# A change to a kernel

A Trainium2 kernel in Tile. Each change is traced through the code before it is run; then its result is given, and at the end why.

## The inputs

From the reference program:

~~~python
D_MODEL = 1024
BATCH = 1
SEQ = 512
DEPTH = 1
N_MEM = 256
D_MIX = D_MODEL
D_SGU = D_MIX // 2
D_ATT = D_MIX - D_SGU
SGU_GROUPS = 8
SGU_GROUP_DIM = D_SGU // SGU_GROUPS
CHUNK = 128
N_HEADS = 8
HEAD_DIM = D_ATT // N_HEADS
DILATED_CONFIGS = ((128, 1), (512, 4), (2048, 16))
ROPE_THETA = 500000.0
ROPE_DIM = HEAD_DIM // 4
X_HEADS = 4
X_HEAD_DIM = D_MODEL // X_HEADS
D_FF = 2816
D_IN = 2 * D_SGU + 3 * D_ATT
NORM_EPS = 1e-6
LN_EPS = 1e-5
MAX_POS_OFFSET = 4096
kernel_name = "hybrid_sgu_dilated_attn_macaron_layer"
F32 = jnp.float32
_drawn_inputs = setup_inputs
def setup_inputs(seed: int = 0) -> dict:
    key = jax.random.key(seed)
    ks = jax.random.split(key, 32)
    def w(k, shape, fan_in):
        return jax.random.normal(k, shape, F32) * (fan_in ** -0.5)
    def gain(k, shape):
        return 1.0 + 0.02 * jax.random.normal(k, shape, F32)
    L = DEPTH
    x = jax.random.normal(ks[0], (BATCH, SEQ, D_MODEL), F32)
    mem = jax.random.normal(ks[1], (BATCH, N_MEM, D_MODEL), F32)
    start = jax.random.randint(ks[2], (BATCH, 1), 0, MAX_POS_OFFSET, dtype=jnp.int32)
    positions = (start + jnp.arange(SEQ, dtype=jnp.int32)[None, :]).astype(jnp.int32)
    return {
        "x": x,
        "mem": mem,
        "positions": positions,
        "ffn1_norm": gain(ks[3], (L, D_MODEL)),
        "ffn1_w_gate": w(ks[4], (L, D_MODEL, D_FF), D_MODEL),
        "ffn1_w_up": w(ks[5], (L, D_MODEL, D_FF), D_MODEL),
        "ffn1_w_down": w(ks[6], (L, D_FF, D_MODEL), D_FF),
        "mix_norm": gain(ks[7], (L, D_MODEL)),
        "w_in": w(ks[8], (L, D_MODEL, D_IN), D_MODEL),
        "sgu_ln_g": gain(ks[9], (L, D_SGU)),
        "sgu_ln_b": 0.02 * jax.random.normal(ks[10], (L, D_SGU), F32),
        "sgu_w_s": w(ks[11], (L, SGU_GROUPS, CHUNK, CHUNK), CHUNK),
        "sgu_b_s": 1.0 + 0.1 * jax.random.normal(ks[12], (L, SGU_GROUPS, CHUNK), F32),
        "out_norm_a": gain(ks[13], (L, D_SGU)),
        "out_norm_b": gain(ks[14], (L, D_ATT)),
        "w_out": w(ks[15], (L, D_MIX, D_MODEL), D_MIX),
        "cross_norm": gain(ks[16], (L, D_MODEL)),
        "mem_norm": gain(ks[17], (L, D_MODEL)),
        "cross_wq": w(ks[18], (L, D_MODEL, D_MODEL), D_MODEL),
        "cross_wk": w(ks[19], (L, D_MODEL, D_MODEL), D_MODEL),
        "cross_wv": w(ks[20], (L, D_MODEL, D_MODEL), D_MODEL),
        "cross_wo": w(ks[21], (L, D_MODEL, D_MODEL), D_MODEL),
        "ffn2_norm": gain(ks[22], (L, D_MODEL)),
        "ffn2_w_gate": w(ks[23], (L, D_MODEL, D_FF), D_MODEL),
        "ffn2_w_up": w(ks[24], (L, D_MODEL, D_FF), D_MODEL),
        "ffn2_w_down": w(ks[25], (L, D_FF, D_MODEL), D_FF),
        "final_norm": gain(ks[26], (D_MODEL,)),
    }
def setup_inputs(seed=0):
    import zlib
    import numpy as np
    out = dict(_drawn_inputs(seed))
    spreads = {}
    factors = {'ffn1_norm': 5.747,
     'mix_norm': 2.769,
     'sgu_ln_g': 8.0,
     'sgu_ln_b': 8.0,
     'out_norm_a': 5.725,
     'out_norm_b': 6.082,
     'cross_norm': 8.0,
     'mem_norm': 8.0,
     'ffn2_norm': 8.0,
     'final_norm': 2.802}
    for name, (base, spread) in spreads.items():
        noise = np.random.default_rng([zlib.crc32(name.encode()), seed]).standard_normal(out[name].shape)
        drawn = base * np.exp(spread * noise) if base else spread * noise
        out[name] = __import__('jax').numpy.asarray(drawn.astype(out[name].dtype))
    for name, factor in factors.items():
        out[name] = (out[name] * factor).astype(out[name].dtype)
    return out
~~~

## The kernel

This version passes the check below. Parts that the changes do not touch are left out, as marked.

~~~python
import numpy as np
import concourse.bacc as _bacc
import concourse.bass as bass
import concourse.tile as tile
from concourse import mybir
from concourse.bass_utils import run_bass_kernel_spmd
F32 = mybir.dt.float32
F32R = mybir.dt.float32r
I32 = mybir.dt.int32
AF = mybir.ActivationFunctionType
ALU = mybir.AluOpType
AX = mybir.AxisListType
P = 128
S = 512
D = 1024
KD = D // P
FF = 2816
NF = FF // P
NCHUNK = 2
CF = NF // NCHUNK
NM = 256
NT = S // P
ATT_SCALE = 0.125
# ... lines 24 to 29 stand in the diff
C_ID, C_MASK, C_TRI, C_FREQ = 0, 128, 640, 768
NCONST = 776
def body(tc, I, out):
    nc = tc.nc
    from contextlib import ExitStack
    ctx = ExitStack()
    with ctx:
        base = ctx.enter_context(tc.tile_pool(name="base", bufs=1))
        hp = ctx.enter_context(tc.tile_pool(name="hp", bufs=40))
        wp = ctx.enter_context(tc.tile_pool(name="wp", bufs=3))
        sm = ctx.enter_context(tc.tile_pool(name="sm", bufs=4))
        pacc = ctx.enter_context(tc.tile_pool(name="pacc", bufs=4, space=bass.MemoryType.PSUM))
        paux = ctx.enter_context(tc.tile_pool(name="paux", bufs=4, space=bass.MemoryType.PSUM))
        gains = base.tile([P, NG], F32, name="gains")
        const = base.tile([P, NCONST], F32, name="const")
        ones = base.tile([P, P], F32, name="ones")
        X = [base.tile([P, S], F32, name=f"x{d}") for d in range(KD)]
        nc.sync.dma_start(gains, I["gains"])
        nc.vector.memset(ones, 1.0)
        ident = const[:, C_ID:C_ID + P]
        def gcol(off, k):
            return gains[:, off + k:off + k + 1]
        def acc_tile():
            return pacc.tile([P, S], F32, name="acc", tag="acc")
        def aux_tile():
            return paux.tile([P, S], F32, name="aux", tag="aux")
        def h_tile(n):
            return hp.tile([P, S], F32R, name=n, tag="h")
        def f32(ap):
            return ap.bitcast(F32)
        def load_weight(src, shape):
            raw = wp.tile([P] + shape, F32, name="wraw", tag="wraw")
            nc.sync.dma_start(raw, src)
            hi = wp.tile([P] + shape, F32R, name="whi", tag="whi")
            nc.scalar.activation(hi, raw, AF.Copy)
            lo = wp.tile([P] + shape, F32R, name="wlo", tag="wlo")
            nc.vector.tensor_sub(lo, raw, f32(hi))
            return hi, lo
        def mm3(ps, a, b, ia, ib, start, stop):
            aH, aL = a[0][ia], a[1][ia]
            bH, bL = b[0][ib], b[1][ib]
            nc.tensor.matmul(ps, lhsT=aH, rhs=bH, start=start, stop=False)
            nc.tensor.matmul(ps, lhsT=aH, rhs=bL, start=False, stop=False)
            nc.tensor.matmul(ps, lhsT=aL, rhs=bH, start=False, stop=stop)
        def rsqrt_cols(ms, n, mul, eps, name):
            v = sm.tile([P, n], F32, name=name + "v", tag="nv")
            nc.vector.tensor_scalar(v, ms, mul, eps, op0=ALU.mult, op1=ALU.add)
            yi = sm.tile([P, n], I32, name=name + "y", tag=name, bufs=2)
            nc.vector.tensor_scalar(yi, v.bitcast(I32), -0.5, 1597463007.0,
                                    op0=ALU.mult, op1=ALU.add)
            y = yi.bitcast(F32)
            t = sm.tile([P, n], F32, name=name + "t", tag="nt")
            for _ in range(3):
                nc.vector.tensor_mul(t, y, y)
                nc.vector.scalar_tensor_tensor(t, t, -0.5, v, op0=ALU.mult, op1=ALU.mult)
                nc.vector.scalar_tensor_tensor(y, t, 1.5, y, op0=ALU.add, op1=ALU.mult)
            return y
# ... lines 87 to 95 stand in the diff
                    nc.scalar.activation(sq, src, AF.Square)
                    nc.gpsimd.tensor_add(self.acc, self.acc, sq)
                self.cnt += 1
            def column(self, dim, name="rcol"):
                nt = self.n // P
                ps = aux_tile()
                for t in range(nt):
                    nc.tensor.matmul(ps[:, t:t + 1], lhsT=self.acc[:, t * P:(t + 1) * P],
                                     rhs=ones[:, 0:1], start=True, stop=True)
                return rsqrt_cols(ps[:, :nt], nt, 1.0 / dim, NORM_EPS, name)
            def rows(self, col, tag="R"):
                nt = self.n // P
                dg = self.pool.tile([P, self.n], F32, name="dg", tag="sq", bufs=2)
                for t in range(nt):
                    nc.vector.tensor_scalar_mul(dg[:, t * P:(t + 1) * P], ident, col[:, t:t + 1])
                ps = aux_tile()
                nc.tensor.matmul(ps[:, :self.n], lhsT=ones, rhs=dg, start=True, stop=True)
                R = self.pool.tile([P, self.n], F32, name="R", tag=tag, bufs=1)
                nc.scalar.activation(R, ps[:, :self.n], AF.Copy)
                return R
        class Norm:
            def __init__(self, off):
# ... lines 118 to 139 stand in the diff
                        f = c * CF + j
                        ps = []
                        for src in (gate, up):
                            w = load_weight(src[f], [KD, P])
                            acc = acc_tile()
# ... lines 145 to 150 stand in the diff
                        nc.scalar.activation(s, gp, AF.Silu)
                        u = fp.tile([P, S], F32, name="u", tag="u")
                        nc.vector.tensor_mul(u, ps[1], R)
                        nc.vector.tensor_mul(u, s, u)
                        hH = fp.tile([P, S], F32R, name="hidH", tag="hidH", bufs=13)
                        hL = fp.tile([P, S], F32R, name="hidL", tag="hidL", bufs=13)
                        split_evac(hH, hL, u)
                        hid[0].append(hH)
                        hid[1].append(hL)
                    for d in range(KD):
                        acc = acc_tile()
                        for j0, j1 in ((0, 6), (6, CF)):
                            w = load_weight(down[c, d, :, j0:j1, :], [j1 - j0, P])
                            for j in range(j0, j1):
                                mm3(acc, w, hid, (slice(None), j - j0), j, j == 0, j == CF - 1)
                        nc.vector.scalar_tensor_tensor(X[d], acc, 0.5, X[d],
                                                       op0=ALU.mult, op1=ALU.add)
                        if c == NCHUNK - 1:
                            nxt.add(d)
        def rotary_tables(pool):
            pi = pool.tile([P, NT], I32, name="pos_i")
            nc.sync.dma_start(pi, I["pos"])
            pf = pool.tile([P, NT], F32, name="pos_f")
            nc.vector.tensor_copy(pf, pi)
            freq = const[:, C_FREQ:C_FREQ + 8]
# ... lines 176 to 188 left out
            for c in (c1, c2, c3):
                nc.vector.scalar_tensor_tensor(ang, kk, -c, ang, op0=ALU.mult, op1=ALU.add)
            lim = float(np.nextafter(np.float32(np.pi), np.float32(0)))
            nc.vector.tensor_scalar(ang, ang, lim, -lim, op0=ALU.min, op1=ALU.max)
            cs = pool.tile([P, 2, NT, 16], F32, name="cs")
            half = pool.tile(shp, F32, name="half")
            nc.scalar.activation(half, ang, AF.Sin, scale=0.5)
            nc.vector.tensor_mul(half, half, half)
            for r in range(2):
                nc.vector.tensor_scalar(cs[:, 0, :, r * 8:r * 8 + 8], half, -2.0, 1.0,
                                        op0=ALU.mult, op1=ALU.add)
                nc.scalar.activation(cs[:, 1, :, r * 8:r * 8 + 8], ang, AF.Sin)
            return cs
        def z_block(norm, blk, evac):
            h = (norm.H, norm.L)
            acc = [acc_tile() for _ in range(NT)]
            for kk in range(4):
                w = load_weight(I["w_in"][blk, kk], [2, S])
                for t in range(NT):
                    for k2 in range(2):
                        k = 2 * kk + k2
                        ts = slice(t * P, (t + 1) * P)
                        mm3(acc[t], h_sl(h, k, ts), w, slice(None), (slice(None), k2),
                            k == 0, k == KD - 1)
            for t in range(NT):
# ... lines 214 to 225 stand in the diff
                nc.sync.dma_start(wsr, I["w_s"])
                tri = const[:, C_TRI:C_TRI + P]
                nc.gpsimd.tensor_mul(wsr, wsr, tri[:, None, :].to_broadcast([P, 8, P]))
                ws = (mp.tile([P, 8, P], F32R, name="wsH", tag="t4", bufs=4),
                      mp.tile([P, 8, P], F32R, name="wsL", tag="t4", bufs=4))
                split_evac(ws[0], ws[1], wsr)
                U = mp.tile([P, NT, S], F32, name="U", tag="t8", bufs=4)
                V = mp.tile([P, NT, S], F32, name="V", tag="t8", bufs=4)
                def gelu_to(dst):
                    def evac(t, acc):
                        nc.scalar.activation(dst[:, t], acc, AF.Gelu, scale=col[:, t:t + 1])
                    return evac
                z_block(norm, 0, gelu_to(U))
                z_block(norm, 1, gelu_to(V))
                qk = {}
                ident_b = ident
                def qk_evac(t, acc):
                    x = mp.tile([P, S], F32, name="qk", tag="qk", bufs=4)
                    nc.scalar.activation(x, acc, AF.Copy, scale=col[:, t:t + 1])
                    xv = x.rearrange("p (h e) -> p h e", h=8)
                    c16 = cs[:, 0, t, None, :].to_broadcast([P, 8, 16])
                    s16 = cs[:, 1, t, None, :].to_broadcast([P, 8, 16])
                    a = mp.tile([P, 8, 16], F32, name="ra", tag="ra", bufs=2)
                    b = mp.tile([P, 8, 16], F32, name="rb", tag="rb", bufs=2)
# ... lines 250 to 254 left out
                qT, kT = {}, {}
                def qk_transpose(b):
                    for m in range(4):
                        ps = aux_tile()
                        for t in range(NT):
                            nc.tensor.transpose(ps[:, t * P:(t + 1) * P],
                                                qk[t][:, m * P:(m + 1) * P], ident_b)
                        hi, lo = h_tile("qkH"), h_tile("qkL")
                        split_evac(hi, lo, ps)
                        (qT if m < 2 else kT)[2 * b + m % 2] = (hi, lo)
                vH = [h_tile("vH") for _ in range(NT)]
                vL = [h_tile("vL") for _ in range(NT)]
                def v_evac(t, acc):
                    r = col[:, t:t + 1]
                    nc.scalar.activation(vH[t], acc, AF.Copy, scale=r)
# ... lines 270 to 277 stand in the diff
                      mp.tile([P, NT, S], F32R, name="vnL", tag="t8", bufs=4))
                for t in range(NT):
                    vt = V[:, t].rearrange("p (g c) -> p g c", g=8)
# ... lines 281 to 287 stand in the diff
                rs = rsqrt_cols(var.rearrange("p t g -> p (t g)"), NT * 8, 1.0 / 64, LN_EPS, "lnr")
                for t in range(NT):
                    vt = V[:, t].rearrange("p (g c) -> p g c", g=8)
                    r = rs[:, t * 8:(t + 1) * 8]
                    nc.vector.tensor_mul(vt, vt, r[:, :, None].to_broadcast(hshape))
                    nc.gpsimd.tensor_mul(V[:, t], V[:, t], lng)
                    nc.gpsimd.tensor_add(V[:, t], V[:, t], lnb)
                    split_evac(vn[0][:, t], vn[1][:, t], V[:, t])
                for g in range(0, 8, 2):
                    ps = aux_tile().rearrange("p (a t c) -> p a t c", a=2, t=NT)
                    for a in range(2):
                        cs_ = slice((g + a) * 64, (g + a + 1) * 64)
                        mm3(ps[:, a], ws, (vn[0][:, :, cs_], vn[1][:, :, cs_]),
                            (slice(None), g + a), slice(None), True, True)
                        nc.vector.scalar_tensor_tensor(U[:, :, cs_], ps[:, a],
                                                       gcol(G_BS, g + a), U[:, :, cs_],
# ... lines 304 to 438 stand in the diff
                nrs = sm.tile([P, NT], F32, name="nrs16", tag="nrs16", bufs=1)
# ... lines 440 to 507 stand in the diff
        for d in range(KD):
            nc.vector.scalar_tensor_tensor(X[d], X[d], gcol(G_FIN, d), R,
                                           op0=ALU.mult, op1=ALU.mult)
            nc.sync.dma_start(out[d], X[d])
def _constants():
    c = np.zeros((P, NCONST), np.float32)
    c[:, C_ID:C_ID + P] = np.eye(P, dtype=np.float32)
    dist = 384 + np.arange(P)[:, None] - np.arange(S)[None, :]
    m = ((dist >= 0) & (dist <= 128)).astype(np.int64)
    m += (dist >= 0) & (dist % 4 == 0)
    m += (dist >= 0) & (dist % 16 == 0)
    c[:, C_MASK:C_MASK + S] = np.where(m > 0, np.log(np.maximum(m, 1)) / ATT_SCALE, -1e30)
    c[:, C_TRI:C_TRI + P] = np.triu(np.ones((P, P), np.float32))
    c[:, C_FREQ:C_FREQ + 8] = np.power(500000.0, -2.0 * np.arange(8) / 16)
# ... lines 522 to 524 left out
def _by_out_tile(w):
    K, N = w.shape
    return np.ascontiguousarray(w.reshape(K // P, P, N // P, P).transpose(2, 1, 0, 3))
def _by_out_block(w):
    K, N = w.shape
    return np.ascontiguousarray(w.reshape(4, 2, P, N // S, S).transpose(3, 0, 2, 1, 4))
def _down(w):
    return np.ascontiguousarray(w.reshape(NCHUNK, CF, P, KD, P).transpose(0, 3, 2, 1, 4))
def pack(x, mem, positions, ffn1_norm, ffn1_w_gate, ffn1_w_up, ffn1_w_down,
         mix_norm, w_in, sgu_ln_g, sgu_ln_b, sgu_w_s, sgu_b_s,
         out_norm_a, out_norm_b, w_out, cross_norm, mem_norm,
# ... lines 536 to 556 left out
        "w_out": _by_out_tile(np.asarray(w_out[0])),
        "wq": _by_out_tile(np.asarray(cross_wq[0])),
        "wk": _by_out_tile(np.asarray(cross_wk[0])),
        "wv": _by_out_block(np.asarray(cross_wv[0])),
        "wo": _by_out_tile(np.asarray(cross_wo[0])),
# ... lines 562 to 578 left out
~~~

## The check

Each version is built for the chip and then run in the instruction-level simulator with its race detector on. The run must end, and the outputs must be finite and agree with the reference within bounds. A version can fail by a data race, a semaphore race, a deadlock, NaN or inf, wrong values, a read of memory that it has not written, or a refusal by the build. The simulator fills memory that was never written with NaN and refuses most reads of bytes that still belong to an earlier tile. Tile gives a tile its slot at its first write; tiles of one tag take their slots in the order in which the code first writes them, while other ready work may be reordered; a deadlock over slots is found when the kernel is built.

## Change 1, to the kernel above

~~~diff
--- before.py
+++ after.py
@@ -24,6 +24,8 @@
 X_SCALE = 0.0625
 LN_EPS = 1e-5
 NORM_EPS = 1e-6
+LAG = 3
+SB = 6
 G_FFN1, G_MIX, G_CROSS, G_MEM, G_FFN2, G_FIN, G_OA, G_OB, G_BS = (
     0, 8, 16, 24, 32, 40, 48, 52, 56)
 NG = 64
@@ -87,9 +89,9 @@
         class Stats:
             def __init__(self, pool, n=S):
                 self.pool, self.n, self.cnt = pool, n, 0
-                self.acc = pool.tile([P, n], F32, name="sqacc", tag="sqacc", bufs=1)
             def add(self, src):
                 if self.cnt == 0:
+                    self.acc = self.pool.tile([P, self.n], F32, name="sqacc", tag="sqacc", bufs=1)
                     nc.scalar.activation(self.acc, src, AF.Square)
                 else:
                     sq = self.pool.tile([P, self.n], F32, name="sq", tag="sq", bufs=2)
@@ -118,22 +120,25 @@
                 self.off = off
                 self.H, self.L = [None] * KD, [None] * KD
                 self.stats = Stats(base)
+            def split(self, d):
+                g = gcol(self.off, d)
+                self.H[d], self.L[d] = h_tile("hH"), h_tile("hL")
+                nc.scalar.activation(self.H[d], X[d], AF.Copy, scale=g)
+                nc.vector.scalar_tensor_tensor(self.L[d], X[d], g, f32(self.H[d]),
+                                               op0=ALU.mult, op1=ALU.subtract)
+            def square(self, d):
+                self.stats.add(X[d])
             def add(self, d):
                 if self.off is not None:
-                    g = gcol(self.off, d)
-                    self.H[d], self.L[d] = h_tile("hH"), h_tile("hL")
-                    nc.scalar.activation(self.H[d], X[d], AF.Copy, scale=g)
-                    nc.vector.scalar_tensor_tensor(self.L[d], X[d], g, f32(self.H[d]),
-                                                   op0=ALU.mult, op1=ALU.subtract)
-                self.stats.add(X[d])
+                    self.split(d)
+                self.square(d)
         def split_evac(hi, lo, src):
             nc.scalar.activation(hi, src, AF.Copy)
             nc.vector.tensor_sub(lo, src, f32(hi))
         def ffn(norm, gate, up, down, nxt):
             h = (norm.H, norm.L)
             with tc.tile_pool(name="ffn", bufs=2) as fp:
-                col = norm.stats.column(D)
-                R = norm.stats.rows(col)
+                R = None
                 for c in range(NCHUNK):
                     hid = ([], [])
                     for j in range(CF):
@@ -145,6 +150,11 @@
                             for k in range(KD):
                                 mm3(acc, w, h, (slice(None), k), k, k == 0, k == KD - 1)
                             ps.append(acc)
+                        if R is None:
+                            if not norm.stats.cnt:
+                                for d in range(KD):
+                                    norm.square(d)
+                            R = norm.stats.rows(norm.stats.column(D))
                         gp = fp.tile([P, S], F32, name="gp", tag="gp")
                         nc.vector.tensor_mul(gp, ps[0], R)
                         s = fp.tile([P, S], F32, name="s", tag="s")
@@ -214,12 +224,12 @@
                 evac(t, acc[t])
         def h_sl(h, k, ts):
             return h[0][k][:, ts], h[1][k][:, ts]
-        def mixers(norm, cs, nxt):
+        def mixers(norm, cs):
             col = norm.stats.column(D)
             hshape = [P, 8, 64]
             with tc.tile_pool(name="mix", bufs=1) as mp:
-                lng = mp.tile([P, S], F32, name="lng", tag="s2", bufs=4)
-                lnb = mp.tile([P, S], F32, name="lnb", tag="s2", bufs=4)
+                lng = mp.tile([P, S], F32, name="lng", tag="s2", bufs=SB)
+                lnb = mp.tile([P, S], F32, name="lnb", tag="s2", bufs=SB)
                 nc.sync.dma_start(lng, I["ln"][0:1, :].to_broadcast([P, S]))
                 nc.sync.dma_start(lnb, I["ln"][1:2, :].to_broadcast([P, S]))
                 wsr = wp.tile([P, 8, P], F32, name="wsr", tag="wraw")
@@ -270,8 +280,9 @@
                     nc.vector.scalar_tensor_tensor(vL[t], acc, r, f32(vH[t]),
                                                    op0=ALU.mult, op1=ALU.subtract)
                 z_block(norm, 2, qk_evac)
+                z_block(norm, 3, v_evac)
                 qk_transpose(0)
-                z_block(norm, 3, v_evac)
+                z_block(norm, 4, qk_evac)
                 mu = mp.tile([P, NT, 8], F32, name="mu")
                 var = mp.tile([P, NT, 8], F32, name="var")
                 vn = (mp.tile([P, NT, S], F32R, name="vnH", tag="t8", bufs=4),
@@ -281,7 +292,7 @@
                     nc.vector.tensor_reduce(mu[:, t], vt, axis=AX.X, op=ALU.add)
                     nc.vector.tensor_scalar(mu[:, t], mu[:, t], 1.0 / 64, None, op0=ALU.mult)
                     nc.vector.tensor_sub(vt, vt, mu[:, t, :, None].to_broadcast(hshape))
-                    sq = mp.tile([P, S], F32, name="vsq", tag="s2", bufs=4)
+                    sq = mp.tile([P, S], F32, name="vsq", tag="s2", bufs=SB)
                     nc.scalar.activation(sq, V[:, t], AF.Square)
                     nc.vector.tensor_reduce(var[:, t], sq.rearrange("p (g c) -> p g c", g=8),
                                             axis=AX.X, op=ALU.add)
@@ -304,135 +315,157 @@
                                                        op0=ALU.add, op1=ALU.mult)
                 ssa = mp.tile([P, NT], F32, name="ssa")
                 for t in range(NT):
-                    sq = mp.tile([P, S], F32, name="usq", tag="s2", bufs=4)
+                    sq = mp.tile([P, S], F32, name="usq", tag="s2", bufs=SB)
                     nc.scalar.activation(sq, U[:, t], AF.Square, accum_out=ssa[:, t:t + 1])
                 ra = rsqrt_cols(ssa, NT, 1.0 / S, NORM_EPS, "ra4")
                 for t in range(NT):
                     nc.gpsimd.tensor_scalar(U[:, t], U[:, t], ra[:, t:t + 1], None, op0=ALU.mult)
-                stats = Stats(mp)
+                stats = Stats(base)
                 YB = mp.tile([P, NT, S], F32, name="YB", tag="t8", bufs=4)
-                def attend(hp_):
-                    yb = YB[:, hp_]
-                    (qH, qL), (kH, kL) = qT[hp_], kT[hp_]
-                    for r in range(2):
-                        rows = slice(r * 64, (r + 1) * 64)
-                        for i in range(NT):
-                            n = (i + 1) * P
-                            N = max(n, 256)
-                            sc = aux_tile()
-                            qs = (rows, slice(i * P, (i + 1) * P))
-                            mm3(sc[:, :N], (qH, qL), (kH, kL), qs, (rows, slice(0, N)),
-                                True, True)
-                            s = mp.tile([P, S], F32, name="s", tag="s2", bufs=4)
-                            nmx = sm.tile([P, 1], F32, name="nmx", tag="nmx")
-                            nc.vector.tensor_tensor_reduce(
-                                out=s[:, :n], in0=sc[:, :n],
-                                in1=const[:, C_MASK + S - n:C_MASK + S],
-                                scale=-ATT_SCALE, scalar=3e38, op0=ALU.add, op1=ALU.min,
-                                accum_out=nmx)
-                            Z = sm.tile([P, 1], F32, name="Z", tag="Z")
-                            nc.scalar.activation(s[:, :n], s[:, :n], AF.Exp, bias=nmx,
-                                                 scale=-1.0, accum_out=Z)
-                            rz = sm.tile([P, 1], F32, name="rz", tag="rz")
-                            nc.vector.reciprocal(rz, Z)
-                            nc.gpsimd.tensor_scalar(s[:, :n], s[:, :n], rz, None, op0=ALU.mult)
-                            tr = aux_tile()
-                            for kt in range(i + 1):
-                                nc.tensor.transpose(tr[:, kt * P:(kt + 1) * P],
-                                                    s[:, kt * P:(kt + 1) * P], ident)
-                            if i % 2 == 0:
-                                nk = i + 2
-                                pt = tuple(mp.tile([P, 4, 256], F32R, name="pt", tag="t4", bufs=4)
-                                           for _ in range(2))
-                                for p in pt:
-                                    nc.gpsimd.memset(f32(p[:, nk - 1, 0:P]), 0.0)
-                            c0 = (i % 2) * P
-                            trv = tr.rearrange("p (k c) -> p k c", k=4)[:, :i + 1]
-                            split_evac(pt[0][:, :i + 1, c0:c0 + P], pt[1][:, :i + 1, c0:c0 + P],
-                                       trv)
-                            if i % 2 == 1:
-                                pv = aux_tile()
-                                for kt in range(nk):
-                                    mm3(pv[:, :256], (vH[kt], vL[kt]), pt,
-                                        (slice(None), slice(hp_ * P, (hp_ + 1) * P)),
-                                        (slice(None), kt), kt == 0, kt == nk - 1)
-                                nc.scalar.activation(yb[rows, (i - 1) * P:(i + 1) * P],
-                                                     pv[rows, :256], AF.Copy)
-                    stats.add(yb)
-                attend(0)
-                attend(1)
-                z_block(norm, 4, qk_evac)
-                qk_transpose(1)
+                units = [(m, r, i) for m in range(4) for r in range(2) for i in range(NT)]
+                prob, pts = {}, {}
+                def scores(u):
+                    m, r, i = units[u]
+                    rows = slice(r * 64, (r + 1) * 64)
+                    n = (i + 1) * P
+                    N = max(n, 256)
+                    sc = aux_tile()
+                    mm3(sc[:, :N], qT[m], kT[m], (rows, slice(i * P, (i + 1) * P)),
+                        (rows, slice(0, N)), True, True)
+                    s = mp.tile([P, S], F32, name="s", tag="s2", bufs=SB)
+                    nmx = sm.tile([P, 1], F32, name="nmx", tag="nmx")
+                    nc.vector.tensor_tensor_reduce(
+                        out=s[:, :n], in0=sc[:, :n], in1=const[:, C_MASK + S - n:C_MASK + S],
+                        scale=-ATT_SCALE, scalar=3e38, op0=ALU.add, op1=ALU.min, accum_out=nmx)
+                    Z = sm.tile([P, 1], F32, name="Z", tag="Z")
+                    nc.scalar.activation(s[:, :n], s[:, :n], AF.Exp, bias=nmx, scale=-1.0,
+                                         accum_out=Z)
+                    rz = sm.tile([P, 1], F32, name="rz", tag="rz")
+                    nc.vector.reciprocal(rz, Z)
+                    nc.gpsimd.tensor_scalar(s[:, :n], s[:, :n], rz, None, op0=ALU.mult)
+                    prob[u] = s
+                def transposes(u):
+                    m, r, i = units[u]
+                    s = prob.pop(u)
+                    tr = aux_tile()
+                    for kt in range(i + 1):
+                        nc.tensor.transpose(tr[:, kt * P:(kt + 1) * P],
+                                            s[:, kt * P:(kt + 1) * P], ident)
+                    if i % 2 == 0:
+                        pts[m, r, i // 2] = tuple(
+                            mp.tile([P, 4, 256], F32R, name="pt", tag="t4", bufs=4)
+                            for _ in range(2))
+                        for p in pts[m, r, i // 2]:
+                            nc.gpsimd.memset(f32(p[:, i + 1, 0:P]), 0.0)
+                    pt = pts[m, r, i // 2]
+                    c0 = (i % 2) * P
+                    split_evac(pt[0][:, :i + 1, c0:c0 + P], pt[1][:, :i + 1, c0:c0 + P],
+                               tr.rearrange("p (k c) -> p k c", k=4)[:, :i + 1])
+                def values(u):
+                    m, r, i = units[u]
+                    if i % 2 == 0:
+                        return
+                    rows = slice(r * 64, (r + 1) * 64)
+                    pv = aux_tile()
+                    pt = pts.pop((m, r, i // 2))
+                    for kt in range(i + 1):
+                        mm3(pv[:, :256], (vH[kt], vL[kt]), pt,
+                            (slice(None), slice(m * P, (m + 1) * P)),
+                            (slice(None), kt), kt == 0, kt == i)
+                    nc.scalar.activation(YB[rows, m, (i - 1) * P:(i + 1) * P],
+                                         pv[rows, :256], AF.Copy)
+                    if r == 1 and i == NT - 1:
+                        stats.add(YB[:, m])
                 yH, yL = [None] * KD, [None] * KD
-                for b in range(4):
-                    ps = aux_tile()
-                    for t in range(NT):
-                        nc.tensor.transpose(ps[:, t * P:(t + 1) * P],
-                                            U[:, t, b * P:(b + 1) * P], ident)
-                    yH[b], yL[b] = h_tile("yH"), h_tile("yL")
-                    g = gcol(G_OA, b)
-                    nc.scalar.activation(yH[b], ps, AF.Copy, scale=g)
-                    nc.vector.scalar_tensor_tensor(yL[b], ps, g, f32(yH[b]),
-                                                   op0=ALU.mult, op1=ALU.subtract)
-                attend(2)
-                attend(3)
-                colb = stats.column(S, "rcolb")
-                Rb = stats.rows(colb, "Rb")
+                nu = len(units)
+                for u in range(nu + LAG + 1):
+                    if u == nu // 2 - LAG - 1:
+                        qk_transpose(1)
+                    if u < nu:
+                        scores(u)
+                    if 0 <= u - LAG < nu:
+                        transposes(u - LAG)
+                    if 0 <= u - LAG - 1 < nu:
+                        values(u - LAG - 1)
+                    if u == nu // 2:
+                        for b in range(4):
+                            ps = aux_tile()
+                            for t in range(NT):
+                                nc.tensor.transpose(ps[:, t * P:(t + 1) * P],
+                                                    U[:, t, b * P:(b + 1) * P], ident)
+                            yH[b], yL[b] = h_tile("yH"), h_tile("yL")
+                            g = gcol(G_OA, b)
+                            nc.scalar.activation(yH[b], ps, AF.Copy, scale=g)
+                            nc.vector.scalar_tensor_tensor(yL[b], ps, g, f32(yH[b]),
+                                                           op0=ALU.mult, op1=ALU.subtract)
+                Rb = stats.rows(stats.column(S, "rcolb"))
                 for b in range(4):
                     nc.vector.scalar_tensor_tensor(YB[:, b], YB[:, b], gcol(G_OB, b), Rb,
                                                    op0=ALU.mult, op1=ALU.mult)
                     yH[4 + b], yL[4 + b] = h_tile("yH"), h_tile("yL")
                     split_evac(yH[4 + b], yL[4 + b], YB[:, b])
-                for d0 in range(0, KD, 4):
-                    acc = [acc_tile() for _ in range(4)]
-                    w = [None] * 4
-                    for part in range(2):
-                        for j in range(4):
-                            if part == 0:
-                                w[j] = load_weight(I["w_out"][d0 + j], [KD, P])
-                            for k in range(4 * part, 4 * part + 4):
-                                mm3(acc[j], w[j], (yH, yL), (slice(None), k), k,
-                                    k == 0, k == KD - 1)
+            return yH, yL
+        def mix_out(y, nxt):
+            for d0 in range(0, KD, 4):
+                acc = [acc_tile() for _ in range(4)]
+                w = [None] * 4
+                for part in range(2):
                     for j in range(4):
-                        nc.vector.tensor_add(X[d0 + j], acc[j], X[d0 + j])
-                        nxt.add(d0 + j)
-        def cross(norm, nxt):
+                        if part == 0:
+                            w[j] = load_weight(I["w_out"][d0 + j], [KD, P])
+                        for k in range(4 * part, 4 * part + 4):
+                            mm3(acc[j], w[j], y, (slice(None), k), k, k == 0, k == KD - 1)
+                for j in range(4):
+                    nc.vector.tensor_add(X[d0 + j], acc[j], X[d0 + j])
+                    nxt.add(d0 + j)
+        def mem_rows():
+            stats = Stats(base, NM)
+            for k in range(0, KD, 4):
+                raw = wp.tile([P, 4, NM], F32, name="mraw0", tag="wraw")
+                nc.sync.dma_start(raw, I["memT"][k:k + 4].rearrange("k p n -> p k n"))
+                for j in range(4):
+                    stats.add(raw[:, j])
+            return stats.rows(stats.column(D, "rcolm"), "mR")
+        def mem_split(pool, mR):
+            mH, mL = [], []
+            for k in range(0, KD, 2):
+                raw = pool.tile([P, 2, NM], F32, name="mraw", tag="mraw", bufs=2)
+                nc.sync.dma_start(raw, I["memT"][k:k + 2].rearrange("k p n -> p k n"))
+                for j in range(2):
+                    nc.vector.scalar_tensor_tensor(raw[:, j], raw[:, j], gcol(G_MEM, k + j), mR,
+                                                   op0=ALU.mult, op1=ALU.mult)
+                hi = h_tile("mH").rearrange("p (k n) -> p k n", k=2)
+                lo = h_tile("mL").rearrange("p (k n) -> p k n", k=2)
+                split_evac(hi, lo, raw)
+                mH += [hi[:, 0], hi[:, 1]]
+                mL += [lo[:, 0], lo[:, 1]]
+            return mH, mL
+        def cross(norm, y, mR, nxt):
             with tc.tile_pool(name="cross", bufs=1) as cp:
-                mr = [cp.tile([P, 4, NM], F32, name="mraw", tag="xpt", bufs=4) for _ in range(2)]
-                mraw = [mr[k // 4][:, k % 4] for k in range(KD)]
-                mstats = Stats(cp, NM)
-                for k in range(KD):
-                    nc.sync.dma_start(mraw[k], I["memT"][k])
-                    mstats.add(mraw[k])
-                mR = mstats.rows(mstats.column(D, "rcolm"))
-                mH = [cp.tile([P, NM], F32R, name=f"mH{k}") for k in range(KD)]
-                mL = [cp.tile([P, NM], F32R, name=f"mL{k}") for k in range(KD)]
-                for k in range(KD):
-                    nc.vector.scalar_tensor_tensor(mraw[k], mraw[k], gcol(G_MEM, k), mR,
-                                                   op0=ALU.mult, op1=ALU.mult)
-                    split_evac(mH[k], mL[k], mraw[k])
+                m = mem_split(cp, mR)
+                mix_out(y, norm)
                 kH = [cp.tile([P, NM], F32R, name=f"kH{k}") for k in range(KD)]
                 kL = [cp.tile([P, NM], F32R, name=f"kL{k}") for k in range(KD)]
                 for d in range(KD):
                     w = load_weight(I["wk"][d], [KD, P])
                     acc = acc_tile()
                     for k in range(KD):
-                        mm3(acc[:, :NM], w, (mH, mL), (slice(None), k), k, k == 0, k == KD - 1)
+                        mm3(acc[:, :NM], w, m, (slice(None), k), k, k == 0, k == KD - 1)
                     split_evac(kH[d], kL[d], acc[:, :NM])
-                vH = [cp.tile([P, D], F32R, name=f"xvH{m}") for m in range(2)]
-                vL = [cp.tile([P, D], F32R, name=f"xvL{m}") for m in range(2)]
+                vH = [cp.tile([P, D], F32R, name=f"xvH{t}") for t in range(2)]
+                vL = [cp.tile([P, D], F32R, name=f"xvL{t}") for t in range(2)]
                 for blk in range(2):
                     acc = [acc_tile() for _ in range(2)]
                     for kk in range(4):
                         w = load_weight(I["wv"][blk, kk], [2, S])
-                        for m in range(2):
+                        for t in range(2):
                             for k2 in range(2):
                                 k = 2 * kk + k2
-                                mm3(acc[m], h_sl((mH, mL), k, slice(m * P, (m + 1) * P)), w,
+                                mm3(acc[t], h_sl(m, k, slice(t * P, (t + 1) * P)), w,
                                     slice(None), (slice(None), k2), k == 0, k == KD - 1)
-                    for m in range(2):
+                    for t in range(2):
                         bs = slice(blk * S, (blk + 1) * S)
-                        split_evac(vH[m][:, bs], vL[m][:, bs], acc[m])
+                        split_evac(vH[t][:, bs], vL[t][:, bs], acc[t])
                 col = norm.stats.column(D)
                 rs = sm.tile([P, NT], F32, name="rs16", tag="rs16", bufs=1)
                 nc.vector.tensor_scalar(rs, col, X_SCALE, None, op0=ALU.mult)
@@ -440,68 +473,93 @@
                 nc.vector.tensor_scalar(nrs, col, -X_SCALE, None, op0=ALU.mult)
                 qH, qL = [None] * KD, [None] * KD
                 oH, oL = [None] * KD, [None] * KD
+                prob = {}
+                def queries(d):
+                    w = load_weight(I["wq"][d], [KD, P])
+                    acc = acc_tile()
+                    for k in range(KD):
+                        mm3(acc, w, (norm.H, norm.L), (slice(None), k), k, k == 0, k == KD - 1)
+                    qH[d], qL[d] = h_tile("qH"), h_tile("qL")
+                    split_evac(qH[d], qL[d], acc)
+                def scores(h, i0):
+                    sc = aux_tile().rearrange("p (a n) -> p a n", a=2)
+                    for a in range(2):
+                        for e in range(2):
+                            d = 2 * h + e
+                            mm3(sc[:, a], h_sl((qH, qL), d, slice((i0 + a) * P, (i0 + a + 1) * P)),
+                                (kH, kL), slice(None), d, e == 0, e == 1)
+                    mx = sm.tile([P, 2], F32, name="mx", tag="nmx")
+                    nc.vector.tensor_reduce(mx, sc, axis=AX.X, op=ALU.max)
+                    nc.vector.tensor_mul(mx, mx, nrs[:, i0:i0 + 2])
+                    p = cp.tile([P, 2, NM], F32, name="xp", tag="xp", bufs=4)
+                    Z = sm.tile([P, 2], F32, name="xZ", tag="Z")
+                    for a in range(2):
+                        nc.scalar.activation(p[:, a], sc[:, a], AF.Exp, bias=mx[:, a:a + 1],
+                                             scale=rs[:, i0 + a:i0 + a + 1],
+                                             accum_out=Z[:, a:a + 1])
+                    rz = sm.tile([P, 2], F32, name="xrz", tag="rz")
+                    nc.vector.reciprocal(rz, Z)
+                    for a in range(2):
+                        nc.gpsimd.tensor_scalar(p[:, a], p[:, a], rz[:, a:a + 1], None,
+                                                op0=ALU.mult)
+                    prob[h, i0] = p
+                def transposes(h, i0, pt):
+                    p = prob.pop((h, i0))
+                    tr = aux_tile().rearrange("p (m a c) -> p m a c", m=2, a=2)
+                    for a in range(2):
+                        for t in range(2):
+                            nc.tensor.transpose(tr[:, t, a], p[:, a, t * P:(t + 1) * P], ident)
+                    cs_ = slice(i0 * P, (i0 + 2) * P)
+                    split_evac(pt[0][:, :, cs_], pt[1][:, :, cs_],
+                               tr.rearrange("p m a c -> p m (a c)"))
+                def values(d, pt):
+                    acc = aux_tile()
+                    for t in range(2):
+                        mm3(acc, (vH[t], vL[t]), pt, (slice(None), slice(d * P, (d + 1) * P)),
+                            (slice(None), t), t == 0, t == 1)
+                    oH[d], oL[d] = h_tile("oH"), h_tile("oL")
+                    split_evac(oH[d], oL[d], acc)
+                queries(0)
+                queries(1)
                 for h in range(4):
-                    for e in range(2):
-                        d = 2 * h + e
-                        w = load_weight(I["wq"][d], [KD, P])
-                        acc = acc_tile()
-                        for k in range(KD):
-                            mm3(acc, w, (norm.H, norm.L), (slice(None), k), k, k == 0, k == KD - 1)
-                        qH[d], qL[d] = h_tile("qH"), h_tile("qL")
-                        split_evac(qH[d], qL[d], acc)
+                    scores(h, 0)
+                    scores(h, 2)
+                    if h < 3:
+                        queries(2 * h + 2)
                     pt = tuple(cp.tile([P, 2, S], F32R, name="xpt", tag="xpt", bufs=4)
                                for _ in range(2))
-                    for i0 in range(0, NT, 2):
-                        tr = aux_tile().rearrange("p (m a c) -> p m a c", m=2, a=2)
-                        for a in range(2):
-                            i = i0 + a
-                            sc = aux_tile()
-                            for e in range(2):
-                                d = 2 * h + e
-                                mm3(sc[:, :NM], h_sl((qH, qL), d, slice(i * P, (i + 1) * P)),
-                                    (kH, kL), slice(None), d, e == 0, e == 1)
-                            mx = sm.tile([P, 1], F32, name="mx", tag="nmx")
-                            nc.vector.tensor_reduce(mx, sc[:, :NM], axis=AX.X, op=ALU.max)
-                            nc.vector.tensor_mul(mx, mx, nrs[:, i:i + 1])
-                            p = cp.tile([P, NM], F32, name="xp", tag="xp", bufs=4)
-                            Z = sm.tile([P, 1], F32, name="xZ", tag="Z")
-                            nc.scalar.activation(p, sc[:, :NM], AF.Exp, bias=mx,
-                                                 scale=rs[:, i:i + 1], accum_out=Z)
-                            rz = sm.tile([P, 1], F32, name="xrz", tag="rz")
-                            nc.vector.reciprocal(rz, Z)
-                            nc.gpsimd.tensor_scalar(p, p, rz, None, op0=ALU.mult)
-                            for m in range(2):
-                                nc.tensor.transpose(tr[:, m, a], p[:, m * P:(m + 1) * P], ident)
-                        cs_ = slice(i0 * P, (i0 + 2) * P)
-                        trf = tr.rearrange("p m a c -> p m (a c)")
-                        split_evac(pt[0][:, :, cs_], pt[1][:, :, cs_], trf)
-                    for e in range(2):
-                        d = 2 * h + e
-                        acc = acc_tile()
-                        for m in range(2):
-                            mm3(acc, (vH[m], vL[m]), pt, (slice(None), slice(d * P, (d + 1) * P)),
-                                (slice(None), m), m == 0, m == 1)
-                        oH[d], oL[d] = h_tile("oH"), h_tile("oL")
-                        split_evac(oH[d], oL[d], acc)
-                for d in range(KD):
-                    w = load_weight(I["wo"][d], [KD, P])
-                    acc = acc_tile()
-                    for k in range(KD):
-                        mm3(acc, w, (oH, oL), (slice(None), k), k, k == 0, k == KD - 1)
-                    nc.vector.tensor_add(X[d], acc, X[d])
-                    nxt.add(d)
+                    transposes(h, 0, pt)
+                    transposes(h, 2, pt)
+                    if h < 3:
+                        queries(2 * h + 3)
+                    values(2 * h, pt)
+                    values(2 * h + 1, pt)
+                for d0 in range(0, KD, 4):
+                    acc = [acc_tile() for _ in range(4)]
+                    w = [None] * 4
+                    for ks in (range(0, 6), range(6, KD)):
+                        for j in range(4):
+                            if w[j] is None:
+                                w[j] = load_weight(I["wo"][d0 + j], [KD, P])
+                            for k in ks:
+                                mm3(acc[j], w[j], (oH, oL), (slice(None), k), k,
+                                    k == 0, k == KD - 1)
+                    for j in range(4):
+                        nc.vector.tensor_add(X[d0 + j], acc[j], X[d0 + j])
+                        nxt.add(d0 + j)
         n1 = Norm(G_FFN1)
         for d in range(KD):
             nc.sync.dma_start(X[d], I["xT"][d])
-            n1.add(d)
+            n1.split(d)
         nc.sync.dma_start(const, I["const"])
         cs = rotary_tables(base)
         n2 = Norm(G_MIX)
         ffn(n1, I["gate1"], I["up1"], I["down1"], n2)
+        mR = mem_rows()
         n3 = Norm(G_CROSS)
-        mixers(n2, cs, n3)
+        y = mixers(n2, cs)
         n4 = Norm(G_FFN2)
-        cross(n3, n4)
+        cross(n3, y, mR, n4)
         n5 = Norm(None)
         ffn(n4, I["gate2"], I["up2"], I["down2"], n5)
         R = n5.stats.rows(n5.stats.column(D))
~~~

### Trace

1. Inventory, in diff order.
- Constants `LAG = 3` and `SB = 6`.
- `Stats`: the `sqacc` tile is created in the first `add`, still `bufs=1` in its pool.
- `Norm` gains `split` and `square`. `ffn` computes R after the first gate/up pair, squaring there if `cnt` is 0.
- `mixers` loses `nxt`; tag "s2" goes from 4 to 6 slots; `z_block` 3 moves before `qk_transpose(0)`, and `z_block` 4 follows.
- Attention becomes `scores`/`transposes`/`values` over 32 units, with `Stats(base)` in place of `Stats(mp)`.
- `mix_out`, `mem_rows` and `mem_split` are new. Memory halves use tag "h", `mR` lives in base, and raw chunks use "wraw" and "mraw".
- `cross`: two score blocks share one aux bank, `xp` is [P,2,256], and wo runs in two groups of four.
- Driver: `n1.split`, and `mem_rows()` between `ffn` and `mixers`.

2. `ffn` for n1. Is `norm.square(d)` too late? n1 only split, so `cnt` is 0. After j=0 the eight squares read X[d], which `scalar_tensor_tensor(X[d], acc, 0.5, X[d]...)` changes only later. R is made before `nc.vector.tensor_mul(gp, ps[0], R)`. For n4, `cnt` is 8, so nothing is added twice. acc use at j=0 is two of four slots, and the R path uses only aux. This closes.

3. Tag "h", 40 slots. n1 takes 16 and n2 takes 16. v takes 8 and makes 40, while n1 is released by the last gate/up matmuls. qk0 takes 8, then qk1 takes 8. After `z_block` 4, n2 is free: v 8 + qk 16 + yH/yL[0..3] 8 = 32, and the last y tiles give 40. In `cross`: y 16 + m 8 + n3 16 = 40, exactly full, with v and qk released by the last `values`. Queries follow `mix_out`, so y is gone. At h=2: n3 16 + q4..q7 8 + o0..o5 12 = 36. At the end, o 16 + n4 16 = 32. No overflow.

4. Attention pipeline. u=0 runs `scores(0)`. u=3 adds `transposes(0)`, and u=4 adds `values(0)`, which returns since i=0. u=5 runs `values(1)`, reading pt (0,0,0) over kt 0..1, as many as the earlier nk=2. At u=12 `qk_transpose(1)` writes qT[2], qT[3], kT[2], kT[3], first read by `scores(16)`. The last trip is u=35, `values(31)`. Live `s` tiles reach four of six. pt pairs: `transposes(2)` at u=5 opens the second while `values(1)` drains the first, so two pairs fill four slots, and the next opens at u=7 after the first is freed at u=5. Each later `memset` zeroes p[:, i+1, 0:P], the block the even row does not fill, before the odd row's values read it. This holds.

5. Tag "sqacc" in base has one slot. Who holds it, and who asks next? n2's accumulator is first written in ffn1 at c=1 through `nxt.add(d)` -> `self.square(d)`. Its only later reader is `column`, which for n2 is called by `col = norm.stats.column(D)` at the top of `mixers`. The driver reads:
`ffn(n1, ..., n2)`, `mR = mem_rows()`, `n3 = Norm(G_CROSS)`, `y = mixers(n2, cs)`.
So `mem_rows` comes between n2's last write and n2's read. Inside it, `stats = Stats(base, NM)` and `stats.add(raw[:, 0])` execute `self.acc = self.pool.tile([P, self.n], F32, name="sqacc", tag="sqacc", bufs=1)` in the same pool under the same tag. The first write, `nc.scalar.activation(self.acc, src, AF.Square)`, needs the one slot, which n2's tile still holds. In the kernel above, memory statistics used `Stats(cp, NM)`, a different pool, so no such wait existed.

6. Can the scheduler escape by moving n2's column matmuls ahead? They need n2's sqacc and `ones`, both ready, and an output `ps = aux_tile()` of tag "aux". Code order of first writes on "aux": after ffn1, `mem_rows` writes its column `ps`, then its rows `ps`; only then does n2's column `ps` follow in `mixers`. Tiles of one tag get their first write in code order. So n2's column waits for the first write of mem's column `ps`. That write is `nc.tensor.matmul(ps[:, t:t + 1], lhsT=self.acc[...]...)` with mem's `self.acc`, which must have been written first.

7. The loop, written out: mem sqacc first write -> needs release of n2 sqacc -> needs n2's column matmuls -> need n2's aux `ps` first written after mem's aux `ps` -> needs mem sqacc. Four edges, closed. Extra free aux slots (four) do not help, because the order edge, not a count, binds. Tag "nv" in `rsqrt_cols` orders the `v` tiles of the same two columns, which are written only after their matmuls. Does any other reader free n2's tile? `self.acc` is read only in `column` and in `gpsimd.tensor_add(self.acc, self.acc, sq)`; the latter are all done in ffn1. Nothing breaks it.

8. Other accumulators. mixers' `Stats(base)` starts in `values` at m=0, after n2's column in code. n3's starts in `mix_out`, after `stats.column(S, "rcolb")`. n4's starts in the wo loop, after n3's `col`. n5's starts in ffn2 at c=1, after n4's column. Only the memory one is placed ahead of its predecessor's read.

9. Four weights with three wp slots in `mix_out` and wo: w[3] needs one of w[0], w[1] and w[2] released, say w[0], which needs the second-part matmuls on acc[0]. Those touch acc[0], already written, and y or oH, already available, so they are ready work that may move ahead of part 0 of j=3. For wo, k=6,7 use oH[6] and oH[7], which come from `values` and do not depend on those weights. No cycle here.

10. Two score blocks in one bank in `cross`: a=0's group finishes before a=1's `start`. The Trainium skill's PSUM page says a first matmul clears the flag bits of the bank, not the data, so a=0's finished sums stay. `mx` is [P,2] and `nrs[:, i0:i0+2]` matches. GpSimd touches only SBUF. `split_evac(hi, lo, raw)` has matching [P,2,256] shapes. Legal.

11. Weighing. Arithmetic and operands look sound, and no other place shows a fault. The cycle in step 7 follows from one-slot sharing and code-ordered first writes, so it holds on every schedule. It should appear while the kernel is being built, before any value is computed. The forecast is a deadlock over the "sqacc" slot, between `mem_rows` and n2's column.

Verdict before the run: it deadlocks (chance of passing: 4 in 100).

### Result

The version deadlocked.

~~~text
DeadlockException: Deadlock detected!
Tile sqacc_2618 (needed by I-2619, InstActivation from kernel.py::95) is waiting for a slot of tag 'sqacc' (without tag= or offset=, a tile's tag is its name) of pool 'base' (bufs=1); all of that tag's slots are held by sqacc_2235.
Tile pt_3661 (needed by I-3663, InstMemset from kernel.py::359) is waiting for a slot of tag 't4' of pool 'mix' (bufs=4); all of that tag's slots are held by pt_3622, pt_3623, wsH_2696, wsL_2697.
Tile sq_2626 (needed by I-2627, InstActivation from kernel.py::98) is waiting for a slot of tag 'sq' (without tag= or offset=, a tile's tag is its name) of pool 'base' (bufs=2); all of that tag's slots are held by sq_2620, sq_2623.
Tile acc_2830 (needed by I-2840, InstMatmult from kernel.py::73) is waiting for a slot of tag 'acc' (without tag= or offset=, a tile's tag is its name) of pool 'pacc' (bufs=4); all of that tag's slots are held by acc_2702, acc_2703, acc_2704, acc_2705.
Tile wraw_2970 (needed by I-2971, InstDMACopy from kernel.py::64) is waiting for a slot of tag 'wraw' (without tag= or offset=, a tile's tag is its name) of pool 'wp' (bufs=3); all of that tag's slots are held by mraw0_2616, mraw0_2629, wraw_2924.
Tile whi_2926 (needed by I-2927, InstActivation from kernel.py::66) is waiting for a slot of tag 'whi' (without tag= or offset=, a tile's tag is its name) of pool 'wp' (bufs=3); all of that tag's slots are held by whi_2836, whi_2866, whi_2896.
If the tiles on a line above must be live at the same time, raise bufs= for their tag or give some of them another tag.
  line 631, in kernel: with tile.TileContext(nc) as tc:
~~~

## Trying a fix

Steps 5 to 7 found this fault. sqacc_2618, needed by I-2619, is `mem_rows`'s accumulator; sqacc_2235 is n2's, holding the only slot of tag 'sqacc' in 'base'. The 256-column accumulator needs a slot of its own, which leaves `mem_rows` where the change put it.

~~~diff
--- before.py
+++ after.py
@@ -92,5 +92,5 @@
             def add(self, src):
                 if self.cnt == 0:
-                    self.acc = self.pool.tile([P, self.n], F32, name="sqacc", tag="sqacc", bufs=1)
+                    self.acc = self.pool.tile([P, self.n], F32, name="sqacc", tag=f"sqacc{self.n}", bufs=1)
                     nc.scalar.activation(self.acc, src, AF.Square)
                 else:
~~~

Only `mem_rows` uses n = NM, so its first write no longer waits for n2; the 512-column accumulators still follow one another after each column. The new slot costs 1 KiB per partition. Against the passing kernel, mR and this slot add 2 KiB in base while the mix pool shrinks by 4 KiB, so space should hold. The other waits look like followers. The remaining risk is a hidden cycle in the new attention order or the four-weight groups. Chance of passing: 86 in 100.

The patched version passed the check.

The run confirms that the deadlock is gone and that no second one hid behind it; the patched version was not run on a chip. The patch cures the fault: the memory sums and n2's accumulator have separate slots, and no order is added. It costs 1 KiB per partition, and `mem_rows` stays where the change put it.

## Why change 1 failed

The rule comes from the stated facts of Tile: a tile gets its slot at its first write, and tiles of one tag are first written in code order. A tile that fills a one-slot tag must therefore have its last reader free to run before the next tile's first write. Before the change the memory sums were safe through `mstats = Stats(cp, NM)`, which took their slot from another pool. The aux edge of the loop rests on the code, since the message prints only slot waits.

On a chip. The build stops while the instructions are being ordered, so no program exists and nothing reaches a chip.

The trace in hindsight. Steps 5 to 7 decided it, and they hold: one sqacc slot, `mem_rows` placed before n2's read, and the aux order that keeps n2's column from going first. The message confirms the slot wait; the aux edge stays a deduction. Step 9's question about three weight slots is settled as no deadlock, since the patched version runs the same `mix_out` and wo loops and passed. Step 10's shared score bank stands in it unchanged too. No finding rested on left-out lines.

To carry over. When a computation that takes a slot of a shared tag is moved earlier and all the slots are held, check that the last readers of a tile that holds one can run before the new first write. A reader that stands later in the code is no fault in itself, as step 9 shows, so long as neither a second shared tag nor anything else it needs puts it behind the newcomer.
